# A change to a kernel

A Trainium2 kernel in Tile. Each change is traced through the code before it is run; then its result is given, and at the end why.

## The inputs

From the reference program:

~~~python
D_MODEL = 1024
BATCH = 1
SEQ = 2048
DEPTH = 1
DEC_BATCH = 1
DEC_SEQ = 64
PAST_LEN = 1024
CHUNK = 64
N_META = 16
EPS = 1e-6
F32 = jnp.float32
SSD_HEADS = 8
SSD_HEAD_DIM = 64
SSD_INNER = SSD_HEADS * SSD_HEAD_DIM
SSD_GROUPS = 2
SSD_STATE = 128
SSD_CONV = 4
SSD_CONV_DIM = SSD_INNER + 2 * SSD_GROUPS * SSD_STATE
SSD_IN = SSD_INNER + SSD_CONV_DIM + SSD_HEADS
RW_HEADS = 8
RW_HEAD_DIM = 64
RW_DIM = RW_HEADS * RW_HEAD_DIM
RW_DECAY_LORA = 64
RW_A_LORA = 64
RW_GATE_LORA = 128
RW_IN = 3 * RW_DIM + RW_DECAY_LORA + RW_A_LORA + RW_GATE_LORA
RW_GN_EPS = 64e-5
HG_HEADS = 4
HG_KEY = 128
HG_VAL = 128
HG_KDIM = HG_HEADS * HG_KEY
HG_VDIM = HG_HEADS * HG_VAL
HG_IN = 2 * HG_KDIM + 2 * HG_VDIM
D_MIX = SSD_INNER + RW_DIM + HG_VDIM
N_IN = SSD_IN + RW_IN + HG_IN
D_FF = -(-8 * D_MODEL // (3 * 256)) * 256
EXP_CLAMP = 60.0
kernel_name = 'hymba_ssd_rwkv7_hgrn2_stream_step'
~~~

The reference program's inputs, by name, type and shape:

~~~text
x_prompt: float32 [1, 2048, 1024]
x_sample: float32 [1, 64, 1024]
state_ssm: float32 [1, 1, 8, 64, 128]
state_conv: float32 [1, 1, 3, 1024]
state_rwkv: float32 [1, 1, 8, 64, 64]
state_shift: float32 [1, 1, 1792]
state_hgrn: float32 [1, 1, 4, 128, 128]
meta_tokens: float32 [16, 1024]
norm1_w: float32 [1, 1024]
w_in: float32 [1, 1024, 5384]
conv_w: float32 [1, 4, 1024]
conv_b: float32 [1, 1024]
dt_bias: float32 [1, 8]
a_log: float32 [1, 8]
d_skip: float32 [1, 8]
ssd_norm_w: float32 [1, 512]
rw_mu: float32 [1, 1792]
rw_w0: float32 [1, 512]
rw_w2: float32 [1, 64, 512]
rw_a0: float32 [1, 512]
rw_a2: float32 [1, 64, 512]
rw_g2: float32 [1, 128, 512]
rw_kk: float32 [1, 512]
rw_ka: float32 [1, 512]
rw_rk: float32 [1, 512]
rw_lnx_w: float32 [1, 512]
rw_lnx_b: float32 [1, 512]
hg_lb_logits: float32 [1, 512]
hg_norm_w: float32 [1, 512]
w_out: float32 [1, 1536, 1024]
norm2_w: float32 [1, 1024]
w_gate: float32 [1, 1024, 2816]
w_up: float32 [1, 1024, 2816]
w_down: float32 [1, 2816, 1024]
final_norm_w: float32 [1024]
~~~

## The kernel

This version passes the check below. Parts that the changes do not touch are left out, as marked.

~~~python
import math
from contextlib import ExitStack
import numpy as np
import concourse.bass as bass
import concourse.tile as tile
from concourse import mybir
F32 = mybir.dt.float32
F32R = mybir.dt.float32r
BF16 = mybir.dt.bfloat16
U8 = mybir.dt.uint8
AF = mybir.ActivationFunctionType
ALU = mybir.AluOpType
PSUM = bass.MemoryType.PSUM
DRAM = bass.MemoryType.DRAM
MUL, ADD, SUB, MAX, MIN = ALU.mult, ALU.add, ALU.subtract, ALU.max, ALU.min
P = 128
D = 1024
KD = D // P
DFF = 2816
NFF = DFF // P
NT = 17
LEN = [80] + [128] * 16
CHUNKS = [[0, 1, 2], [3, 4, 5], [6, 7, 8], [9, 10, 11], [12, 13, 14], [15, 16]]
BLOCKS = [[0, 1], [2, 3], [4, 5]]
EARLY = [[0, 1, 2], [3, 4, 5], [6, 7, 8]]
LATE = [[9, 10, 11, 12], [13, 14, 15, 16]]
GB, SB_ = 2, 3
RB, WB = 3, 5
HEAD = 4
EPS = 1e-6
CDEC = math.exp(-0.5)
CF = 2
GKS = 1
GLO = 3
URB = 6
RWX, HSX, HSD = 1.08, 1.03, 6.0
COL = 1 / 2360
AHEAD = 4
KOUT = [8, 9, 10, 11, 0, 1, 2, 3, 4, 5, 6, 7]
DB, UB = 1, 5
DSTEP = (-1, 2, 6, 9)
FW = 3
NH = 4
SWITCH = 18
PRE = 3
TAIL = 4
CW = 384
Z0, XBC0, DT0, RW0, HG0 = 0, 512, 1536, 1544, 3336
_CV = {}
_n = 0
for _name, _w in (
    ("convw", 32), ("convb", 8), ("ssdw", 4), ("mu", 14),
    ("kk", 4), ("ka", 4), ("rk", 4), ("lnw", 4), ("lnb", 4), ("lbl", 4), ("hgw", 4),
    ("shift0", 14), ("conv0", 24), ("wa0", 8), ("vmask", 1), ("smask", 1),
):
    _CV[_name] = (_n, _n + _w)
    _n += _w
NCV = _n
NCB = 24
def _bc(ap, dim, n):
    u = ap.unsqueeze(dim)
    shape = list(u.shape)
    shape[dim] = n
    return u.broadcast_to(shape)
def body(tc, A, O):
    nc = tc.nc
    V, S, G, T = nc.vector, nc.scalar, nc.gpsimd, nc.tensor
    sbs = BLOCKS
    last_tile = CHUNKS[sbs[-1][-1]][-1]
    es = ExitStack()
    def pool(st, name, bufs=1, **kw):
        return st.enter_context(tc.tile_pool(name=name, bufs=bufs, **kw))
    cst = pool(es, "cst")
    stA = ExitStack()
    mc = pool(stA, "mc", side="right")
    dram = pool(es, "scr", space=DRAM)
    uid = [0]
    def mk(p, shape, dt=F32, tag=None, bufs=None):
        uid[0] += 1
        kw = {} if bufs is None else {"bufs": bufs}
        return p.tile(list(shape), dt, tag=tag, name=f"{tag}_{uid[0]}", **kw)
    def const(name, shape, dt=F32, p=None):
        return (p or mc).tile(list(shape), dt, tag=name, name=name)
    def cload(name, shape, src=None, p=None):
        t = const(name, shape, p=p)
        nc.sync.dma_start(t, A[name] if src is None else src)
        return t
    def mm(out, lhsT, rhs, start, stop, more=False):
        return T.matmul(out, lhsT, rhs, start=start, stop=stop, skip_group_check=more)
    def in_turn(ins):
        for a, b in zip(ins, ins[1:]):
            tc.add_manual_dep(b.ins, a.ins.name, mybir.DependencyInfo(
                mybir.DependencyClass.NoSync, mybir.DependencyReason.DATA), reason="in turn")
    flat = lambda ap: ap.rearrange("p a b -> p (a b)")
    by = lambda ap, n: ap.rearrange("p (a b) -> p a b", b=n)
    h64 = lambda ap: by(ap, 64)
    ring = pool(es, "ring")
    gps = pool(es, "gps", space=PSUM)
    mx = pool(stA, "mx", side="right")
    mps = pool(stA, "mps", space=PSUM)
    dtp = pool(stA, "dtp", side="right")
    dst = mk(dtp, [P, CW], tag="dst", bufs=1)
    stX, stY, stE, stG = ExitStack(), ExitStack(), ExitStack(), ExitStack()
    gx = pool(stX, "gx", side="right")
    hp = [pool(stE, "h0", reuse_waits="tile"), pool(stG, "h1")]
    gp = pool(stG, "gp")
    hbuf = lambda i: [mk(hp[i], [P, KD, CW], F32R, tag=tag, bufs=1) for tag in ("hhi", "hlo")]
    def x_rows(t):
        if t == 0:
            return [(A["x_sample"], 0, 64), (A["meta"], 64, 16)]
        return [(A["x_prompt"][(t - 1) * P:t * P, :], 0, P)]
    def fetch(tiles):
        xs = []
        for t in tiles:
            xt = mk(gx, [P, D], tag="x", bufs=3)
            for src, r0, n in x_rows(t):
                nc.sync.dma_start(xt[r0:r0 + n], src)
            xs.append(xt)
        return xs
    def norm_rows(p, name, tag="nw"):
        w = mk(p, [P, D], tag=tag, bufs=1)
        nc.sync.dma_start(w, A[name].partition_broadcast(P))
        return w
    x0 = fetch(CHUNKS[sbs[0][0]][:1])
    nw1 = norm_rows(gx, "norm1")
    ident = cload("ident", [P, P], p=cst)
    cv = cload("cvec", [P, NCV])
    cb = cload("cbc", [P, NCB], A["cbc"].partition_broadcast(P))
    c = lambda n: cv[:, _CV[n][0]:_CV[n][1]]
    b4 = lambda ap: _bc(ap, 2, P)
    half = const("half", [P, 8], p=cst)
    G.memset(half, -0.5)
    epsk = const("epsk", [P, 1])
    G.memset(epsk, 1e-12)
    rmask = const("rmask", [P, 8, 64], BF16)
    G.memset(rmask, 1.0)
    G.memset(rmask[:, :, 0:1], 0.0)
    Pt = const("Pt", [P, 8, 65])
    G.memset(Pt[:, :, 0:1], 1.0)
    TT = const("TT", [P, 8, 64])
    G.memset(TT, 0.0)
    carry, scarry = const("carry", [P, 14]), const("scarry", [P, 14])
    ccarry, sccarry = const("ccarry", [P, 8, 3]), const("sccarry", [P, 8, 3])
    lb, oml, tmp4, mx4 = (const(n, [P, 4]) for n in ("lb", "oml", "tmp4", "mx4"))
    V.tensor_copy(mx4, c("lbl"))
    V.tensor_tensor(tmp4, c("lbl"), mx4, SUB)
    S.activation(tmp4, tmp4, AF.Exp)
    V.reciprocal(mx4, tmp4)
    V.tensor_tensor(tmp4, tmp4, mx4, MUL)
    V.tensor_tensor(lb, tmp4, tmp4, SUB)
    V.tensor_scalar(oml, lb, -1.0, 1.0, MUL, ADD)
    nea = const("nea", [P, 8])
    S.activation(nea, cb[:, 8:16], AF.Exp)
    V.tensor_scalar(nea, nea, -1.0, None, MUL)
    omu = const("omu", [P, 14])
    V.tensor_scalar(omu, c("mu"), -1.0, 1.0, MUL, ADD)
    cwh = const("cwh", [P, 40])
    V.tensor_scalar(cwh, cv[:, _CV["convw"][0]:_CV["convb"][1]], 0.5, None, MUL)
    kah = const("kah", [P, 4])
    V.tensor_scalar(kah, c("ka"), 0.5, None, MUL)
# ... lines 161 to 164 left out
    NG = {"rw": 14, "hg": 20, "ss": 12}
    scr = {(g, ci): dram.tile([P, len(CHUNKS[ci]), n, P], F32, tag=f"{g}{ci}", name=f"{g}{ci}")
           for g, n in NG.items() for ci in range(len(CHUNKS))}
    cscr = [dram.tile([len(ts), 8, P], F32, tag=f"cu{ci}", name=f"cu{ci}") for ci, ts in enumerate(CHUNKS)]
    yscr = [[dram.tile([P, 4, P], F32, tag=f"y{k}_{t}", name=f"y{k}_{t}") for t in range(NT)] for k in range(3)]
# ... lines 170 to 173 left out
    def load_unit(src):
# ... lines 175 to 180 left out
        raw = mk(ring, [P, 512], tag="raw", bufs=RB)
# ... lines 182 to 185 left out
        d = split[key] = dram.tile([P, 2, 512], F32, tag=f"w{units[0]}", name=f"w{units[0]}")
        nc.sync.dma_start(d, wt)
        return hi, lo
    def inv_rms(p, ss, n, w, mult, eps):
        V.tensor_scalar(ss[:n], ss[:n], mult, eps, MUL, ADD)
        rs = mk(p, [P, w], tag=f"rs{w}", bufs=2)
        G.tensor_tensor(rs[:n], ss[:n], half[:n, 0:w], ALU.pow)
        return rs
# ... lines 194 to 207 left out
    def transposed(h, k4, n, hi, lo, col, bank):
        pt = by(bank(), P)
        for k in range(4):
            T.transpose(pt[:, k, :n], h[:n, k * P:(k + 1) * P], ident[:n, :n])
        ho, lw = (x[:, 4 * k4:4 * k4 + 4, col:col + n] for x in (hi, lo))
        S.activation(ho, pt[:, :, :n], AF.Copy)
        V.tensor_tensor(lw, pt[:, :, :n], ho.bitcast(F32), SUB)
# ... lines 215 to 239 left out
        raw = mk(ring, [P, 512], tag="raw", bufs=RB)
# ... lines 241 to 251 left out
    class Chunk:
        def __init__(self, ci):
            self.ci, self.tiles = ci, CHUNKS[ci]
            self.lens = [LEN[t] for t in self.tiles]
            self.N = sum(self.lens)
            self.nt = len(self.tiles)
            self.offs = [sum(self.lens[:i]) for i in range(self.nt)]
            self.first = self.tiles[0] == 0
        def fetch(self):
            self.x = fetch(self.tiles)
# ... lines 262 to 271 left out
        def store(self, g, ct, st):
            d = scr[g, self.ci]
            if self.first:
                nc.sync.dma_start(d[:, 0, ct, 0:80], st[:, 0:80])
                nc.sync.dma_start(d[:, 1:, ct, :], by(st[:, 80:self.N], P))
            else:
                nc.sync.dma_start(d[:, :, ct, :], by(st[:, :self.N], P))
        def stage(self):
            return mk(gp, [P, CW], tag="stage", bufs=SB_)
        def rw(self, ct, ps):
            N = self.N
# ... lines 283 to 302 left out
        def hg(self, ct, ps):
            N = self.N
# ... lines 305 to 320 left out
        def rows(self, g, s0, w, fn):
            banks = yield from gemm_tm(w, self.hT, list(zip(self.offs, self.lens)))
            for j, (n, ps) in enumerate(zip(self.lens, banks)):
                for hf in range(2):
                    st = self.stage()[:, :256]
                    if n < P:
                        G.memset(st[64:], 0.0)
                    fn(st[:n], ps[:n, 256 * hf:256 * hf + 256])
                    nc.sync.dma_start(scr[g, self.ci][:, j, s0 + 2 * hf:s0 + 2 * hf + 2, :], by(st, P))
        def v(self):
            return self.rows("hg", 8, A["w_v"], lambda st, ps: S.activation(st, ps, AF.Copy))
        def z(self):
            def gate(st, ps):
                S.activation(st, ps, AF.Tanh, scale=0.5)
                V.scalar_tensor_tensor(st, st, 1.0, ps, ADD, MUL)
            return self.rows("ss", 8, A["w_z"], gate)
        def xb(self, ct, ps):
            N = self.N
            raw = mk(gp, [P, CW + 8], tag="graw", bufs=GB)
            if self.first:
                M = N + 3
                G.tensor_copy(raw[:, 0:3], by(c("conv0"), 3)[:, ct, :])
                G.memset(raw[:, 67:70], 0.0)
                S.activation(raw[:, 3:67], ps[:, 0:64], AF.Copy)
                S.activation(raw[:, 70:3 + M], ps[:, 64:N], AF.Copy)
                G.tensor_copy(sccarry[:, ct, :], raw[:, 64:67])
            else:
                M = N
                G.tensor_copy(raw[:, 0:3], ccarry[:, ct, :])
                S.activation(raw[:, 3:3 + N], ps[:, :N], AF.Copy)
            G.tensor_copy(ccarry[:, ct, :], raw[:, M:M + 3])
            cvt = mk(gp, [P, CW + 8], tag="gcv", bufs=GB)
            tap = lambda j: cwh[:, 8 * j + ct:8 * j + ct + 1]
            S.activation(cvt[:, :M], raw[:, 3:3 + M], AF.Identity, scale=tap(3), bias=tap(4))
            for j in range(3):
                V.scalar_tensor_tensor(cvt[:, :M], raw[:, j:j + M], tap(j), cvt[:, :M], MUL, ADD)
            st = self.stage()
            if self.first:
                S.activation(st[:, 0:64], cvt[:, 0:64], AF.Tanh)
                S.activation(st[:, 64:N], cvt[:, 67:M], AF.Tanh)
                V.scalar_tensor_tensor(st[:, 0:64], st[:, 0:64], 1.0, cvt[:, 0:64], ADD, MUL)
                V.scalar_tensor_tensor(st[:, 64:N], st[:, 64:N], 1.0, cvt[:, 67:M], ADD, MUL)
            else:
                S.activation(st[:, :N], cvt[:, :N], AF.Tanh)
                V.scalar_tensor_tensor(st[:, :N], st[:, :N], 1.0, cvt[:, :N], ADD, MUL)
            self.store("ss", ct, st)
        def dt(self, ps):
            N, nt = self.N, self.nt
            q0 = 32 * (self.ci % 2)
            st, idq = dst[q0:q0 + 16], ident[q0:q0 + 16, q0:q0 + 16]
            S.activation(st[:, :N], ps[:16, :N], AF.Copy)
            yield
            pt = by(gbank()[:, :48], 16)
            for j in range(nt):
                n, o = self.lens[j], self.offs[j]
                T.transpose(pt[:n, j, :], st[:, o:o + n], idq)
            sm = lambda tag: mk(gp, [P, 3, 8], tag=tag, bufs=1)[:, :nt]
            dx, ax, u, u2, pl = sm("dx"), sm("ax"), sm("du"), sm("du2"), sm("pl")
            bias = _bc(cb[:, 0:8], 1, nt)
            if self.first:
                G.memset(dx, 0.0)
                V.tensor_tensor(dx[:80, 0, :], pt[:80, 0, 0:8], cb[:80, 0:8], ADD)
                V.tensor_tensor(dx[:, 1:, :], pt[:, 1:nt, 0:8], bias[:, 1:], ADD)
                V.tensor_tensor(dx[:80, 0, :], pt[:80, 0, 8:16], dx[:80, 0, :], ADD)
                V.tensor_tensor(dx[:, 1:, :], pt[:, 1:nt, 8:16], dx[:, 1:, :], ADD)
            else:
                V.tensor_tensor(dx, pt[:, :nt, 0:8], bias, ADD)
                V.tensor_tensor(dx, pt[:, :nt, 8:16], dx, ADD)
            V.scalar_tensor_tensor(ax, dx, -1.0, dx, MUL, MAX)
            S.activation(ax, ax, AF.Exp, scale=-1.0)
            V.tensor_scalar(u, ax, 2.0, None, ADD)
            V.reciprocal(u, u)
            V.tensor_tensor(u, u, ax, MUL)
            V.tensor_tensor(u2, u, u, MUL)
            V.tensor_scalar(pl, u2, 1.0 / 15.0, None, MUL)
            for k in (13, 11, 9, 7, 5, 3):
                V.scalar_tensor_tensor(pl, pl, 1.0 / k, u2, ADD, MUL)
            V.scalar_tensor_tensor(pl, pl, 1.0, u, ADD, MUL)
            V.tensor_scalar(dx, dx, 0.0, None, MAX)
            res = mk(dtp, [P, 2, 3, 8], tag="dt", bufs=4)
            V.scalar_tensor_tensor(res[:, 0, :nt], pl, 2.0, dx, MUL, ADD)
            if self.first:
                V.tensor_scalar(res[:, 0, 0], res[:, 0, 0], c("vmask"), None, MUL)
            la = res[:, 1]
            V.tensor_tensor(la[:, :nt], res[:, 0, :nt], _bc(nea, 1, nt), MUL)
            j0 = 1 if self.first else 0
            yield
            p1 = gbank()[:, 0:72].rearrange("p (a j h) -> p a j h", a=3, h=8)
            mm(flat(p1[:, 0, j0:nt]), triu, flat(la[:, j0:nt]), True, True)
            mm(flat(p1[:, 1, j0:nt]), ones, flat(la[:, j0:nt]), True, True)
            if self.first:
                mm(p1[:, 0, 0], triu0, la[:, 0], True, True)
                mm(p1[:, 1, 0], blk1, la[:, 0], True, True)
                mm(p1[:, 2, 0], ones[0:64, :], la[0:64, 0], True, True)
            cu = mk(dtp, [P, 3, 8], tag="cu", bufs=4)
            ex = mk(dtp, [P, 3, 3, 8], tag="ex", bufs=4)
            V.tensor_copy(cu[:, :nt], p1[:, 0, :nt])
            V.tensor_copy(ex[:, 0, :nt], p1[:, 0, :nt])
            V.tensor_tensor(ex[:, 1, :nt], p1[:, 1, :nt], cu[:, :nt], SUB)
            V.tensor_copy(ex[:, 2, j0:nt], p1[:, 1, j0:nt])
            if self.first:
                V.tensor_copy(ex[:, 2, 0], p1[:, 2, 0])
            S.activation(ex[:, :, :nt], ex[:, :, :nt], AF.Exp)
            if self.first:
                V.tensor_scalar(ex[:, 0, 0], ex[:, 0, 0], c("smask"), None, MUL)
            yield
            pt = gbank()
            for j in range(nt):
                T.transpose(pt[:8, j * P:(j + 1) * P], cu[:, j], ident)
            S.activation(st[:8, :nt * P], pt[:8, :nt * P], AF.Copy)
            nc.sync.dma_start(cscr[self.ci].rearrange("j h i -> h j i"), by(st[:8, :nt * P], P))
            self.dtres, self.cu, self.ex = res, cu, ex
    chunk = {ci: Chunk(ci) for ci in sum(sbs, [])}
    first = chunk[sbs[0][0]]
    first.x = x0 + fetch(first.tiles[1:])
    def g1(cis, fn, w, cts, after=None):
        for ct in cts:
            banks = yield from gemm_cm(w[ct], [(chunk[ci].hT, chunk[ci].N) for ci in cis])
            for ci, ps in zip(cis, banks):
                getattr(chunk[ci], fn)(ct, ps)
            if after:
                after(ct)
    CB_ = 2
    cbank = lambda: mk(mps, [P, 512], tag="c", bufs=CB_)
    hbank = lambda: mk(mps, [P, 512], tag="h", bufs=1)
    ur = lambda: mk(mx, [P, 512], tag="ur", bufs=URB)
    us = lambda: mk(mx, [P, 512], tag="us", bufs=UB)
    b4k = lambda: mk(mx, [P, 1024], tag="b4k", bufs=3)
    def head_sums(x, y, s):
        V.tensor_tensor(s, x, y, MUL)
        hi, lo = ur().bitcast(F32R), ur().bitcast(F32R)
        S.activation(hi, s, AF.Copy)
        V.tensor_tensor(lo, s, hi.bitcast(F32), SUB)
        yield 2.0
        ps = cbank()
        mm(ps, blk1r, hi, True, False)
        mm(ps, blk1r, lo, False, True)
        return ps
    def rw_mixer(t):
        ci, j = where[t]
        n = LEN[t]
        rin = mk(mx, [P, 14, P], tag="rin", bufs=1)
        if t == 0:
            G.memset(rin[:, :, 80:], 0.0)
        nc.sync.dma_start(rin[:, :, :n], scr["rw", ci][:, j, :, :n])
        yield 8.0
        rv, kv, vt = rin[:, 0:4], rin[:, 4:8], rin[:, 8:12]
        S.activation(rin[0:64, 12], rin[0:64, 12], AF.Tanh)
        sg = mk(mx, [P, P], tag="sg", bufs=1)
        S.activation(sg, rin[:, 13], AF.Tanh, scale=0.5)
        V.tensor_scalar(sg, sg, 0.5, 0.5, MUL, ADD)
        yield 1.0
        pw, pa = cbank(), cbank()
        in_turn([mm(o[:, p * P:(p + 1) * P], wa2[r, p * P:(p + 1) * P], rin[r, 12], True, True)
                 for p in range(4) for r, o in ((slice(64, 128), pa), (slice(0, 64), pw))])
        cum = ur()
        for p in range(4):
            S.activation(by(cum, P)[:, p], by(pw, P)[:, p], AF.Tanh, scale=0.5, bias=wab[:, p:p + 1])
        V.tensor_scalar(cum, cum, 0.5, 0.5, MUL, ADD)
        if t == 0:
            G.memset(by(cum, P)[:, :, 80:], 0.0)
        a = by(ur(), P)
        for p in range(4):
            S.activation(a[:, p], by(pa, P)[:, p], AF.Tanh, scale=0.5, bias=wab[:, 4 + p:5 + p])
        yield 2.5
        V.tensor_tensor_scan(cum, flat(rmask), cum, 0.0, MUL, ADD)
        S.activation(Pt[:, :, 1:65], h64(cum), AF.Exp, scale=-CDEC)
        S.activation(cum, cum, AF.Exp, scale=CDEC)
        yield 1.0
        pi = h64(cum)
        kk = by(ur(), P)
        V.tensor_tensor(kk, kv, b4(c("kk")), MUL)
        kp = by(ur(), P)
        pss = yield from head_sums(flat(kk), flat(kk), flat(kp))
        S.activation(flat(kp), pss, AF.Ln, bias=epsk)
        S.activation(flat(kp), flat(kp), AF.Exp, scale=-0.5)
        yield 1.5
        V.tensor_tensor(kk, kk, kp, MUL)
        V.scalar_tensor_tensor(kp, a, -1.0, b4(kah), ADD, MUL)
        V.scalar_tensor_tensor(kp, kp, 1.0, kv, ADD, MUL)
        bv = mk(mx, [P, 4, P], tag="bv", bufs=1)
        V.tensor_tensor(bv, rv, b4(c("rk")), MUL)
        psb = yield from head_sums(flat(bv), flat(kp), flat(bv))
        V.tensor_tensor(bv, by(psb, P), vt, MUL)
        V.tensor_tensor(bv, bv, b4(c("lnb")), ADD)
        yield 1.5
        ptv = Pt.rearrange("p (a c) q -> p a c q", c=2)
        v5 = lambda ap: ap.rearrange("p a (c q) -> p a c q", q=64)
        V.tensor_tensor(v5(rv), v5(rv), ptv[:, :, :, 1:65], MUL)
        V.scalar_tensor_tensor(v5(kv), v5(kk), -1.0, ptv[:, :, :, 0:64], MUL, MUL)
        V.scalar_tensor_tensor(kk, a, 1.0, kk, ADD, MUL)
        BK = b4k().rearrange("p (a b c) -> p a b c", b=2, c=64)
        V.scalar_tensor_tensor(BK[:, :, 0, :], h64(flat(kk)), 0.5, pi, MUL, MUL)
        V.tensor_tensor(BK[:, :, 1, :], h64(flat(kp)), pi, MUL)
        yield 4.0
        L = mk(mx, [P, 2, 8, P], tag="L", bufs=1)
        for p2 in range(2):
            pb = cbank(), cbank()
            ins = []
            for i in range(4):
                p, cc = 2 * p2 + i // 2, i % 2
                for e in (1, 0):
                    r = slice(64 * e, 64 * e + 64)
                    ins.append(mm(pb[e][:, i * P:(i + 1) * P], flat(BK[r, 2 * p + cc, :, :]),
                                  rin[r, p:8:4, 64 * cc:64 * cc + 64], True, True))
            in_turn(ins)
            for e in range(2):
                V.tensor_tensor(L[:, e, 4 * p2:4 * p2 + 4, :], by(pb[e], P), _bc(rwmask, 1, 4), MUL)
            yield 2.0
        psc = dram.tile([2, 2, 8, 32, 32], F32, tag="psc", name=f"psc{t}", bufs=2)
        for d in range(2):
            for e in range(2):
                nc.sync.dma_start(psc[d, e].rearrange("q i t -> i q t"),
                            L[32 * d:32 * d + 32, e, :, RWA + 32 * d:RWA + 32 * d + 32])
        bk3 = BK.rearrange("p a b c -> p a (b c)")
        V.tensor_tensor(bk3, bk3, Pt[:, :, 64:65].broadcast_to([P, 8, P]), MUL)
        pc = mk(mx, [P, 8], tag="pc", bufs=1)
        V.tensor_copy(pc, Pt[:, :, 64])
        yield 2.0
        Up = b4k().rearrange("p (a b) -> p a b", b=32)
        Xp = mk(mx, [P, 8, 32], tag="Xp", bufs=1)
        tp = mk(mx, [P, 128], tag="tp", bufs=1)
        for g in range(4):
            nc.sync.dma_start(flat(Up[32 * g:32 * g + 32]), psc.rearrange("d e q i t -> (d e q) (i t)"))
        G.tensor_copy(Xp, xinit)
        tbk = by(b4k(), P)
        for q in range(2):
            pb = cbank()
            for i in range(4):
                T.transpose(pb[:, i * P:(i + 1) * P], flat(BK[:, 4 * q + i]), ident)
            S.activation(tbk[:, 4 * q:4 * q + 4, :], by(pb, P), AF.Copy)
            yield 1.0
        Z = b4k().rearrange("p (c h q) -> p c h q", c=2, q=64)
        G.memset(Z[0:64], 0.0)
        pv = cbank()
        for p in range(4):
            T.transpose(pv[:, p * P:(p + 1) * P], vt[:, p], ident)
        for cc in range(2):
            S.activation(flat(Z[64:128, cc]), pv[64 * cc:64 * cc + 64, :], AF.Copy)
        for q in range(31):
            m, w = q // 4 + 1, 31 - q
            tv = by(tp[:, 0:m * w], w)
            V.tensor_tensor(tv, _bc(Xp[:, 0:m, q], 2, w), _bc(Up[:, q, q + 1:32], 1, m), MUL)
            V.tensor_tensor(Xp[:, 0:m, q + 1:32], Xp[:, 0:m, q + 1:32], tv, ADD)
            if q % 4 == 3:
                yield 3.5
        yield 1.0
        psx = dram.tile([32, 32, 32], F32, tag="psx", name=f"psx{t}", bufs=2)
        for g in range(4):
            nc.sync.dma_start(psx.rearrange("q (m g) t -> g q m t", g=4)[g], Xp[32 * g:32 * g + 32])
        for d in range(2):
            for e in range(2):
                q0, r = 16 * d + 8 * e, slice(64 * e + 32 * d, 64 * e + 32 * d + 32)
                nc.sync.dma_start(TT[r, :, 32 * d:32 * d + 32], psx[q0:q0 + 8].rearrange("q i t -> i q t"))
        XA, XT = ur(), ur()
        nc.sync.dma_start(by(XA[0:32], 32), psx[0:16].rearrange("q i t -> i q t"))
        yield 6.0
        V.transpose(XT[0:32], XA[0:32])
        yield 1.0
        py = cbank()
        up = [slice(64 * e, 64 * e + 32) for e in range(2)]
        dn = [slice(64 * e + 32, 64 * e + 64) for e in range(2)]
        for q in range(8):
            for e in range(2):
                mm(py[dn[e], q * 32:(q + 1) * 32], L[0:32, e, q, RWA + 32:RWA + 64], by(XT[0:32], 32)[:, 8 * e + q], True, True)
        V.tensor_copy(XA[dn[0], 0:256], py[dn[0], 0:256])
        S.activation(XA[dn[1], 0:256], py[dn[1], 0:256], AF.Copy)
        yield 1.0
        px = cbank()
        for q in range(8):
            for e in range(2):
                mm(px[up[e], q * 32:(q + 1) * 32], XA[dn[e], q * 32:(q + 1) * 32], TT[dn[e], q, 32:64], True, True)
        V.tensor_copy(TT[up[0], :, 32:64], by(px[up[0], 0:256], 32))
        S.activation(TT[up[1], :, 32:64], by(px[up[1], 0:256], 32), AF.Copy)
        yield 1.0
        half_ = [slice(64 * e, 64 * e + 64) for e in range(2)]
        hd = [(p, e) for p in range(4) for e in range(2)]
        zc = lambda cc, p, e: Z[:, cc, 2 * p + e, :]
        before = []
        for cc in range(2):
            if t == 0 and cc == 1:
                state[0] = mk(mx, [P, 4, P], tag="Srw", bufs=3)
                G.memset(state[0], 0.0)
            Srw = state[0]
            before.append(Srw)
            pr = cbank()
            o = lambda p, e: pr[half_[e], p * 64:(p + 1) * 64]
            for p, e in hd:
                mm(o(p, e), kv[half_[e], p, half_[cc]], Srw[half_[e], p, half_[e]], p == 0, False)
            for p, e in hd:
                mm(o(p, e), L[:, e, 2 * p + cc, RWA:RWA + 64], zc(cc, p, e), False, p == 3)
            new = state[0] = mk(mx, [P, 4, P], tag="Srw", bufs=3)
            G.tensor_tensor(new, Srw, _bc(pc[:, cc:8:2], 2, P), MUL)
            RH = ur()
            V.tensor_copy(RH[:, 0:128], pr[:, 0:128])
            S.activation(RH[:, 128:256], pr[:, 128:256], AF.Copy)
            yield 1.0
            pz = cbank()
            o = lambda p, e: pz[half_[e], p * 64:(p + 1) * 64]
            for p, e in hd:
                mm(o(p, e), TT[half_[e], 2 * p + cc, :], RH[half_[e], p * 64:(p + 1) * 64], True, True)
            V.tensor_copy(Z[0:64, cc, 0:8:2, :], h64(pz[0:64, 0:256]))
            S.activation(Z[0:64, cc, 1:8:2, :], h64(pz[64:128, 0:256]), AF.Copy)
            yield 1.0
            pd = cbank()
            o = lambda p, e: pd[half_[e], p * 64:(p + 1) * 64]
            ins = [mm(o(p, e), tbk[:, 2 * p + cc, half_[e]], zc(cc, p, e), True, True) for p, e in hd]
            for e in range(2):
                r = half_[e]
                V.tensor_tensor(new[r, :, r], h64(pd[r, 0:256]), new[r, :, r], ADD)
            if t == 0 and cc == 0:
                for e in range(2):
                    r = half_[e]
                    G.dma_start(O["s_rwkv"][r], new[r, :, r])
            yield 1.0
        po = mk(mps, [P, 512], tag="po", bufs=1)
        in_turn(ins[-1:] + [mm(po[half_[cc], p * P:(p + 1) * P], rv[:, p, half_[cc]], before[cc][:, p, :], p == 0, False)
                            for p in range(4) for cc in range(2)] + [
            mm(po[half_[cc], h * 64:(h + 1) * 64], L[:, h % 2, h // 2 * 2 + cc, 64 - RWA:128 - RWA], Z[:, cc, h, :], False, h == 7)
            for h in range(8) for cc in range(2)])
        yield 1.0
        if t == last_tile:
            for e in range(2):
                r = half_[e]
                G.dma_start(O["p_rwkv"][r], state[0][r, :, r])
        streams.append(Stream(rw_tail(t, po, sg, bv), RWX))
    def rw_tail(t, po, sg, bv):
        of = ur()
        os_ = h64(of)
        S.activation(of, po, AF.Copy)
        stt = mk(mx, [P, 8, 6], tag="bst", bufs=1)
        ag = mk(mx, [P, 8, 2], tag="bag", bufs=1)
        for h in range(8):
            V.bn_stats(stt[:, h, :], os_[:, h, :])
        for h in range(8):
            V.bn_aggr(ag[:, h, :], stt[:, h, :])
        rs, rs2 = mk(mx, [P, 8], tag="rs8", bufs=1), mk(mx, [P, 8], tag="rs8b", bufs=1)
        V.tensor_scalar(rs, ag[:, :, 1], 64e-5, None, ADD)
        G.tensor_tensor(rs2, rs, half, ALU.pow)
        V.tensor_tensor(os_, os_, ag[:, :, 0:1].broadcast_to([P, 8, 64]), SUB)
        V.tensor_tensor(os_, os_, _bc(rs2, 2, 64), MUL)
        yield 6.0
        ptr = by(cbank(), P)
        for p in range(4):
            T.transpose(ptr[:, p, :], of[:, p * P:(p + 1) * P], ident)
        pg = by(cbank(), P)
        for p in range(4):
            mm(pg[:, p, :], g2[:, p * P:(p + 1) * P], sg, True, True)
        ys = by(ur(), P)
        V.tensor_tensor(ys, ptr, b4(c("lnw")), MUL)
        V.tensor_tensor(ys, ys, bv, ADD)
        V.tensor_tensor(ys, pg, ys, MUL)
        G.dma_start(yscr[1][t], ys)
        done.add((1, t))
        yield 0.0
    def hg_mixer(t):
        ci, j = where[t]
        n = LEN[t]
        hin = mk(mx, [P, 20, P], tag="hin", bufs=1)
        src = scr["hg", ci][:, j]
        if t == 0:
            G.memset(hin[:, 0:4, 80:], 0.0)
            G.memset(hin[:, 4:8, 80:], 1.0)
            G.memset(hin[:, 12:20, 80:], 0.0)
            for a, b, m in ((0, 8, n), (8, 12, P), (12, 20, n)):
                nc.sync.dma_start(hin[:, a:b, :m], src[:, a:b, :m])
        else:
            nc.sync.dma_start(hin, src)
        Q, F, vi, gate, K = (hin[:, 4 * i:4 * i + 4] for i in range(5))
        yield
        At = mk(mx, [P, 4, P], tag="At", bufs=1)
        def key_sums(x, y, s, hi, lo):
            shape = list(x.shape)
            s_, n = s, s.shape[1]
            if len(shape) == 4:
                s_ = s.rearrange("p (g a b) -> p g a b", a=2, b=2)
            elif len(shape) == 3:
                s_ = s.rearrange("p (a b) -> p a b", b=shape[2])
            V.tensor_tensor(s_, x, y, MUL)
            hi, lo = hi.bitcast(F32R), lo.bitcast(F32R)
            S.activation(hi, s, AF.Copy)
            (G if GKS else V).tensor_tensor(lo, s, hi.bitcast(F32), SUB)
            yield
            pb = hbank()[:, :n]
            mm(pb, onesr, hi, True, False)
            mm(pb, onesr, lo, False, True)
            return pb
        p0 = yield from key_sums(K, Q, flat(At), us(), us())
        V.tensor_tensor(At, by(p0, P), _bc(ident, 1, 4), MUL)
        V.tensor_tensor(Q, Q, F, MUL)
        yield
        tot = F
        b = 1
        while b <= 64:
            if b < 64 or t != 0:
                if b == 1:
                    kq = [x.rearrange("p h (m two) -> p h m two", two=2) for x in (K, Q, At)]
                    s1, hl1 = us(), us()
                    p1 = yield from key_sums(kq[0][:, :, :, 0], kq[1][:, :, :, 1], s1[:, 0:256], hl1[:, 0:256], hl1[:, 256:512])
                    mk1 = hgm[:, 0, :].rearrange("p (m two) -> p m two", two=2)[:, :, 1]
                    V.copy_predicated(kq[2][:, :, :, 1], _bc(mk1, 1, 4), by(p1, 64))
                elif b == 2:
                    kq = [x.rearrange("p h (m four) -> p (h m) four", four=4) for x in (K, Q)]
                    p2 = yield from key_sums(_bc(kq[0][:, :, 0:2], 3, 2), _bc(kq[1][:, :, 2:4], 2, 2), us(), us(), us())
                    p2 = p2.rearrange("p (h m a b) -> p h m a b", h=4, a=2, b=2)
                    a4 = At.rearrange("p h (m four) -> p h m four", four=4)
                    for jj in range(2):
                        mk2 = hgm[:, 1 + jj, :].rearrange("p (m four) -> p m four", four=4)
                        for h in range(4):
                            V.copy_predicated(a4[:, h, :, 2:4], mk2[:, :, 2:4], p2[:, h, :, jj, :])
                elif b <= 8:
                    pl = by(hbank(), P)
                    for h in range(4):
                        mm(pl[:, h, :], K[:, h, :], Q[:, h, :], True, True)
                    if b < 8:
                        V.copy_predicated(At, _bc(hgm[:, 3, :], 1, 4), pl)
                else:
                    for h in range(4):
                        for r0 in range(0, P, 2 * b):
                            mm(pl[r0:r0 + b, h, r0 + b:r0 + 2 * b], K[:, h, r0:r0 + b], Q[:, h, r0 + b:r0 + 2 * b], True, True)
                nb = 64 // b
                qv = Q.rearrange("p h (n two b) -> p (h n) two b", two=2, b=b)
                kv = K.rearrange("p h (n two b) -> p (h n) two b", two=2, b=b)
                tv = tot.rearrange("p h (n two) -> p (h n) two", two=2)
                V.tensor_tensor(qv[:, :, 1, :], qv[:, :, 1, :], tv[:, :, 0:1].broadcast_to([P, 4 * nb, b]), MUL)
                V.tensor_tensor(kv[:, :, 0, :], kv[:, :, 0, :], tv[:, :, 1:2].broadcast_to([P, 4 * nb, b]), MUL)
                nt_ = mk(mx, [P, 4, nb], tag=f"tot{nb}", bufs=1)
                V.tensor_tensor(flat(nt_), tv[:, :, 0], tv[:, :, 1], MUL)
                tot = nt_
                if b < 8:
                    yield
            b *= 2
        V.copy_predicated(At, _bc(hgm[:, 4 if t else 5, :], 1, 4), pl)
        yield
        pk = hbank()
        for h in range(4):
            T.transpose(pk[:, h * P:(h + 1) * P], K[:, h, :], ident)
        Kt = F
        S.activation(flat(Kt), pk, AF.Copy)
        if t == 0:
            G.memset(Q[:, :, 64:], 0.0)
        yield
        po = hbank()
        for h in range(4):
            o = po[:, h * P:(h + 1) * P]
            mm(o, At[:, h, :], vi[:, h], True, False)
            mm(o, Q[:, h, :], Shg[:, h, :], False, True)
        ss = mk(mx, [P, 4], tag="hss", bufs=1)
        yt = Q
        S.activation(flat(yt), po, AF.Copy)
        for h in range(4):
            S.activation(At[:, h], yt[:, h], AF.Square, accum_out=ss[:, h:h + 1])
        rs = inv_rms(mx, ss, P, 4, 1.0 / P, EPS)
        yield
        segs = [(0, P, tot[:, :, 0:1])] if t else [(0, 64, tot[:, :, 0:1]), (64, P, None)]
        for si, (r0, r1, tt) in enumerate(segs):
            pd = by(hbank(), P)
            for h in range(4):
                mm(pd[:, h, :], Kt[r0:r1, h, :], vi[r0:r1, h], True, True)
            if tt is not None:
                V.tensor_tensor(Shg, Shg, tt.broadcast_to([P, 4, P]), MUL)
                V.tensor_tensor(Shg, pd, Shg, ADD)
            else:
                V.tensor_copy(Shg, pd)
            if t == 0 and si == 0:
                G.dma_start(O["s_hgrn"].rearrange("h k v -> k h v"), Shg)
        if t == last_tile:
            G.dma_start(O["p_hgrn"].rearrange("h k v -> k h v"), Shg)
        for h in range(4):
            S.activation(yt[:, h], yt[:, h], AF.Copy, scale=rs[:, h:h + 1])
        yield
        pt = by(hbank(), P)
        for h in range(4):
            T.transpose(pt[:, h, :], yt[:, h], ident)
        V.tensor_tensor(gate, gate, b4(hgwh), MUL)
        V.tensor_tensor(K, pt, gate, MUL)
        G.dma_start(yscr[2][t], K)
        done.add((2, t))
    def ss_mixer(t):
        ci, j = where[t]
        n = LEN[t]
        sin = mk(mx, [P, 12, P], tag="sin", bufs=1)
        src = scr["ss", ci][:, j]
        if t == 0:
            G.memset(sin[:, 0:8, 80:], 0.0)
            nc.sync.dma_start(sin[:, 0:8, :n], src[:, 0:8, :n])
            nc.sync.dma_start(sin[:, 8:12], src[:, 8:12])
        else:
            nc.sync.dma_start(sin, src)
        x, Bm, Cm, z = sin[:, 0:4], sin[:, 4:6], sin[:, 6:8], sin[:, 8:12]
        ch = chunk[ci]
        dt, cu = ch.dtres[:, 0, j], ch.cu[:, j]
        ex = [ch.ex[:, i, j] for i in range(3)]
        sm = lambda tag, w=8: mk(mx, [P, w], tag=tag, bufs=1)
        tri = triu if t else triu0
        dec = mk(mx, [P, 8, P], tag="dec", bufs=DB)
        nc.sync.dma_start(flat(dec), cscr[ci][j:j + 1].rearrange("o h i -> o (h i)").partition_broadcast(P))
        for h in range(8):
            S.activation(dec[:, h, :], dec[:, h, :], AF.Relu, scale=-1.0, bias=cu[:, h:h + 1])
        S.activation(dec, dec, AF.Exp, scale=-1.0)
        M2 = [dec[:, 0:4], dec[:, 4:8]]
        yield
        pcb = hbank()
        for g in range(2):
            mm(pcb[:, g * P:(g + 1) * P], Bm[:, g], Cm[:, g], True, True)
        for g in range(2):
            T.transpose(pcb[:, 256 + g * P:256 + (g + 1) * P], Bm[:, g], ident)
        cB_ = us()
        cbm = by(cB_[:, 0:256], P)
        V.tensor_tensor(cbm, by(pcb[:, 0:256], P), _bc(tri, 1, 2), MUL)
        Bt = cB_[:, 256:512]
        S.activation(Bt, pcb[:, 256:512], AF.Copy)
        for g in range(2):
            V.tensor_tensor(M2[g], M2[g], _bc(cbm[:, g, :], 1, 4), MUL)
        yield
        px = hbank()
        for q in range(4):
            T.transpose(px[:, q * P:(q + 1) * P], x[:, q], ident)
        xdt = flat(x)
        V.tensor_tensor(h64(xdt), h64(px), _bc(dt, 2, 64), MUL)
        yb = us()
        V.tensor_tensor(h64(yb), h64(px), _bc(cb[:, 16:24], 2, 64), MUL)
        xw = us()
        V.tensor_tensor(h64(xw), h64(xdt), _bc(ex[1], 2, 64), MUL)
        yield
        pY = hbank()
        for h in range(8):
            for r in (slice(0, 64), slice(64, 128)):
                mm(pY[r, h * 64:(h + 1) * 64], M2[h // 4][:, h % 4, r], xdt[:, h * 64:(h + 1) * 64], True, True)
        V.tensor_tensor(yb, pY, yb, ADD)
        yield
        pI = hbank()
        for g in range(2):
            mm(pI[:, g * 256:(g + 1) * 256], Cm[:, g], Sss[:, g * 256:(g + 1) * 256], True, True)
        yi = flat(M2[0])
        V.tensor_tensor(h64(yi), h64(pI), _bc(ex[0], 2, 64), MUL)
        V.tensor_tensor(yb, yb, yi, ADD)
        yield
        segs = [(0, P, True)] if t else [(0, 64, True), (64, P, False)]
        for si, (r0, r1, carry_) in enumerate(segs):
            pS = hbank()
            for g in range(2):
                mm(pS[:, g * 256:(g + 1) * 256], Bt[r0:r1, g * P:(g + 1) * P], xw[r0:r1, g * 256:(g + 1) * 256], True, True)
            if carry_:
                V.tensor_tensor(h64(Sss), h64(Sss), _bc(ex[2], 2, 64), MUL)
                V.tensor_tensor(Sss, pS, Sss, ADD)
            else:
                V.tensor_copy(Sss, pS)
            if t == 0 and si == 0:
                G.dma_start(O["s_ssm"], Sss)
        if t == last_tile:
            G.dma_start(O["p_ssm"], Sss)
        yield
        V.tensor_tensor(yb, flat(z), yb, MUL)
        ss = sm("sss", 2)
        for g in range(2):
            S.activation(yi[:, g * 256:(g + 1) * 256], yb[:, g * 256:(g + 1) * 256], AF.Square, accum_out=ss[:, g:g + 1])
        rs = inv_rms(mx, ss, P, 2, 1.0 / 256, 4 * EPS)
        for g in range(2):
            S.activation(yb[:, g * 256:(g + 1) * 256], yb[:, g * 256:(g + 1) * 256], AF.Copy, scale=rs[:, g:g + 1])
        yield
        pt = by(hbank(), P)
        for q in range(4):
            T.transpose(pt[:, q, :], yb[:, q * P:(q + 1) * P], ident)
        ys = M2[1]
        V.tensor_tensor(ys, pt, b4(c("ssdw")), MUL)
        G.dma_start(yscr[0][t], ys)
        done.add((0, t))
    def hs_mixer(t):
        live = [hg_mixer(t), ss_mixer(t)]
        while live:
            live = [g for g in live if next(g, g) is not g]
            yield HSD
    streams, done = [], set()
    ready = {"rw": [], "hs": []}
    now = [0.0]
    class Stream:
        def __init__(self, gen, scale):
            self.gen, self.scale, self.t, self.live = gen, scale, now[0], True
        def step(self):
            d = next(self.gen, None)
            if d is None:
                self.live = False
            else:
                self.t = max(self.t, now[0] - 1.0) + d * self.scale
    def mixers(kind, fn):
        for t in range(last_tile + 1):
            while t not in ready[kind]:
                yield 0.5
            yield from fn(t)
    def weave(*gens):
        gens = list(gens)
        while gens:
            for g in list(gens):
                d = next(g, None)
                if d is None:
                    gens.remove(g)
                else:
                    yield d
    def flow(gen):
        for cost in gen:
            now[0] += cost
            for s in list(streams):
                while s.live and s.t <= now[0]:
                    s.step()
            streams[:] = [s for s in streams if s.live]
    def drain(keys):
        while not all(k in done for k in keys):
            for s in list(streams):
                s.step()
            streams[:] = [s for s in streams if s.live]
    ALLY = lambda tiles: [(k, t) for k in range(3) for t in tiles]
    RWA = 64
    flow(first.load())
    triu = cload("triu", [P, P])
    triu0 = cload("triu0", [P, P])
    wa2 = cload("wa2", [P, 512])
    g2 = cload("g2", [P, 512])
    hgm = const("hgm", [P, 6, P], U8)
    raw8 = by(mk(mx, [P, 1024], tag="b4k", bufs=3), P)
    nc.sync.dma_start(raw8[:, 0:6], A["hgmask"])
    nc.sync.dma_start(raw8[:, 6], A["blk1"])
# ... lines 943 to 978 left out
            def after(ct):
                if ct in DSTEP:
                    for d in dts:
                        next(d, None)
# ... lines 983 to 1009 left out
    def squares(p, xt, n, hf, s2):
        dump = mk(p, [P, 512], tag="w2k", bufs=4)
        S.activation(dump[:n], xt[:, hf * 512:hf * 512 + 512], AF.Square, accum_out=s2[:n, hf:hf + 1])
# ... lines 1013 to 1024 left out
    class Ffn:
        def __init__(self, tiles):
            self.tiles, self.W = tiles, FW * P
            self.due = self.ya = None
            self.nt = len(tiles)
            self.lens = [P if t else 64 for t in tiles]
            self.N = sum(self.lens)
            self.offs = [sum(self.lens[:i]) for i in range(self.nt)]
        def w2k(self):
            return mk(self.fp, [P, 512], tag="w2k", bufs=4)
        def hl(self, p, tag, n, bufs=1):
            return [mk(p, [P, n, self.W], F32R, tag=tag + x, bufs=bufs) for x in ("hi", "lo")]
        def rows(self, m, hl, k0, yr=None):
            for i, t in enumerate(self.tiles):
                yr = yr or mk(yp[0], [P, 4, P], tag="yr", bufs=2)
                nc.sync.dma_start(yr, yscr[m][t])
                hi, lo = (x[:, k0:k0 + 4, i * P:i * P + P] for x in hl)
                S.activation(hi, yr, AF.Copy)
                V.tensor_tensor(lo, yr, hi.bitcast(F32), SUB)
                yr = None
        def start(self):
            yr = mk(yp[0], [P, 4, P], tag="yr", bufs=2)
            self.y3 = self.hl(yp[0], "y3", 4)
            self.rows(2, self.y3, 0, yr)
        def more_rows(self):
            self.ya = hbuf(0)
            for m in range(2):
                self.rows(m, self.ya, 4 * m)
# ... lines 1053 to 1059 left out
            def residual():
                self.acc = mk(fp, [P, self.nt, D], tag="acc", bufs=1)
                for i, t in enumerate(tiles):
                    nc.sync.dma_start(self.acc[:self.lens[i], i, :], x_rows(t)[0][0])
                return self.acc
            def scaled(i):
                hs[i] = self.w2k(), self.w2k()
                rms_scaled(fp, acc[:, i, :], self.lens[i], nw, hs[i], s2[i])
            def add(i):
                n = self.lens[i]
                V.tensor_tensor(acc[:n, i, cs], banks[i][:n], acc[:n, i, cs], ADD)
            def mms(i, k, wh, wl):
                yh, yl = (ya[0][:, k], ya[1][:, k]) if k < 8 else (y3[0][:, k - 8], y3[1][:, k - 8])
                ti = slice(i * P, i * P + P)
                mm(banks[i], yh[:, ti], wh, k == KOUT[0], False)
                mm(banks[i], yh[:, ti], wl, False, False)
                mm(banks[i], yl[:, ti], wh, False, k == KOUT[-1])
# ... lines 1077 to 1112 left out
        def ffn(self, fa, fb):
            NS = slice(0, self.N)
# ... lines 1115 to 1129 left out
        def rest(self):
            f0, mhi, mlo = self.due
            fw = norm_rows(self.fp, "fw")
            wds = [self.down_units(f0, hf) for hf in range(2)]
            for i in range(self.nt):
                for hf in range(2):
                    self.down_tile(i, hf, mhi, mlo, wds[hf])
                    yield 3 * CF * 512 * COL
                self.final(i, fw)
        def down(self, f0, mhi, mlo):
            for hf in range(2):
                wds = self.down_units(f0, hf)
                for i in range(self.nt):
                    self.down_tile(i, hf, mhi, mlo, wds)
                    yield 3 * CF * 512 * COL
        def down_units(self, f0, hf):
            return [load_unit(A["w_down"][f * P:(f + 1) * P, hf * 512:hf * 512 + 512]) for f in range(f0, f0 + CF)]
# ... lines 1147 to 1155 left out
        def final(self, i, fw):
            t, n = self.tiles[i], self.lens[i]
            final_norm(self.fp, self.acc[:n, i, :], t, n, fw, G)
# ... lines 1159 to 1161 left out
    def first_rows():
        yp.append(pool(stY, "fy", side="right", reuse_waits="tile"))
        drain(ALLY(EARLY[0]))
        fs[0].start()
# ... lines 1166 to 1181 left out
    def t_sums(key, q, queue):
        def ld(n):
            r = mk(ring, [P, 512], tag="raw", bufs=RB)
            queue.dma_start(r, q[n])
            return r
        def st(n, r):
            d = tdram[key, n] = dram.tile([P, 512], F32, tag=f"{key}{n}", name=f"{key}{n}")
            G.dma_start(d, r)
# ... lines 1190 to 1200 left out
    def quarters(key, kk):
        if key in ("w_gate", "w_up"):
            return [A[key][2 * kk + f][:, h * 512:h * 512 + 512] for h in range(2) for f in range(2)]
        if key == "wo":
            k = kk // 2 * 4 + kk % 2
            return [A["w_out"][d, k + 2 * h] for h in range(2) for d in range(2)]
        return [A["w_down"][(2 * kk + h) * P:(2 * kk + h + 1) * P, d * 512:d * 512 + 512] for h in range(2) for d in range(2)]
    def prep_sums():
        for key, kks in (("wo", (4, 5, 0, 1, 2, 3)), ("w_gate", range(PRE)), ("w_up", range(PRE))):
            for kk in kks:
                t_sums(f"{key}{kk}", quarters(key, kk), nc.sync)
                yield 35.0
    def parts(raw):
        wt = mk(ring, [P, 2, 512], F32, tag="w", bufs=WB)
        hi, lo = wt[:, 0].bitcast(F32R), wt[:, 1].bitcast(F32R)
        S.activation(hi, raw, AF.Copy)
        V.tensor_tensor(lo, raw, wt[:, 0], SUB)
        return hi, lo
    def b_part(key, kk, n):
        if n[0] == "b":
            return load_unit(quarters(key, kk)[("b11", "b12", "b21", "b22").index(n)])
        raw = mk(ring, [P, 512], tag="raw", bufs=RB)
        nc.sync.dma_start(raw, tdram[f"{key}{kk}", n])
        return parts(raw)
    PRODS = [("a11", "b11", 0, True, (0, 0)), ("s3", "t3", 1, True, (1, 1)), ("s2", "t2", 0, False, (1, 0)),
# ... lines 1226 to 1235 left out
            def mms(j, kk, op, wu):
                (ah, al), (wh, wl) = op, wu
                js = slice(j * P, j * P + P)
                mm(ps[j], ah[:, js], wh, fresh and kk == order[0], False, not fresh)
                mm(ps[j], ah[:, js], wl, False, False, not fresh)
                mm(ps[j], al[:, js], wh, False, kk == order[-1], not fresh)
# ... lines 1242 to 1263 left out
    def op_tile(tag="op"):
        if tag == "op":
            opn[0] += 1
            p, tag, bufs = (lq, "op", 3) if opn[0] % 4 else (lqx, "opx", 1)
        else:
            p, bufs = lqa, 3
        o = mk(p, [P, 2, 4, 512], F32, tag=tag, bufs=bufs)
        return o[:, 0].bitcast(F32R), o[:, 1].bitcast(F32R)
    def to_parts(hi, lo, src):
        S.activation(hi, src, AF.Copy)
        V.tensor_tensor(lo, src, hi.bitcast(F32), SUB)
    tile_of = lambda h, j: LATE[h][j]
    xs2 = [[dram.tile([P, D], F32, tag=f"xs{h}{j}", name=f"xs{h}{j}") for j in range(NH)] for h in range(2)]
    streams += [Stream(mixers("rw", rw_mixer), RWX), Stream(mixers("hs", hs_mixer), HSX)]
    flow(projection())
    stG.close()
# ... lines 1280 to 1328 left out
    def scaled(h, j):
        hs[h, j] = [mk(lo_, [P, 512], tag="w2k", bufs=4) for _ in range(2)]
        rms_scaled(lo_, acc[h][j], P, nw, hs[h, j])
        G.dma_start(xs2[h][j], acc[h][j])
    def turned(h, j, k4):
        pt = by(ybank(), P)
        for k in range(4):
            T.transpose(pt[:, k, :], hs[h, j][k4][:, k * P:(k + 1) * P], ident)
        return pt
    hop = {}
    def second_rows(a):
        if a == "s1":
            for j in range(2):
                scaled(1, j)
# ... lines 1343 to 1378 left out
    msc = {(n, g): dram.tile([P, 4, 512], F32, tag=f"m{n}{g}", name=f"m{n}{g}") for n, *_ in PRODS for g in range(3)}
    def columns(key, i):
        q = dict(zip(("b11", "b12", "b21", "b22"), quarters(key, i)))
        raw = {}
# ... lines 1383 to 1392 left out
        def prod(ps, a, b, first=True):
            hi, lo = parts(raw[b]) if b in raw else b_part(key, i, b)
            ah, al = hop[a]
            for k in range(4):
                wh, wl = (x[:, k * P:(k + 1) * P] for x in (hi, lo))
                mm(ps, wh, ah[:, k], first and k == 0, False, not first)
                mm(ps, wh, al[:, k], False, False, not first)
                mm(ps, wl, ah[:, k], False, k == 3, not first)
        def copy(tag, ps, bufs):
            r = mk(lc if tag[1] == "2" else lp, [P, 512], tag=tag, bufs=bufs)
            with tc.high_priority() if i < PRE else ExitStack():
                S.activation(r, ps, AF.Copy)
            return r
# ... lines 1406 to 1443 left out
        def __init__(self, i):
            self.i, self.gens, self.out = i, [columns("w_gate", i), columns("w_up", i)], [None, None]
        def step(self):
            for n, g in enumerate(self.gens):
                try:
                    next(g)
                except StopIteration as e:
                    self.out[n] = e.value
# ... lines 1452 to 1484 left out
    def m_group(name, kks):
        n = len(kks)
        hi, lo = op_tile()
        for a in range(0, n, 2):
            w = min(2, n - a)
            raw = mk(lm, [P, 2, 512], tag="mraw", bufs=3)
            nc.sync.dma_start(raw[:, :w], msc[name, kks[0] // 4][:, a:a + w])
            to_parts(hi[:, a:a + w], lo[:, a:a + w], raw[:, :w])
        return [(hi[:, i], lo[:, i]) for i in range(n)]
    ahead_ = m_group("a11", range(4))
    sq = [mk(l2, [P, 2], tag="sq", bufs=NH) for _ in range(NH)]
    def rows_done(a):
        for j in range(NH):
            if a == "s1":
                final_norm(l2, acc[1][j], tile_of(1, j), P, fw, G)
            elif a == "a12":
                squares(l2, acc[0][j], P, 0, sq[j])
# ... lines 1502 to 1511 left out
def _chan(a):
    a = a.reshape(-1, a.shape[-1] // P, P)
    return a.transpose(2, 0, 1).reshape(P, -1)
def _cm_units(w, cols):
    w = w[:, cols[0]:cols[1]]
    n = w.shape[1] // P
    return np.ascontiguousarray(w.reshape(KD, P, n, P).transpose(2, 1, 0, 3).reshape(n, P, KD * P))
def _tm_units(w, ku, kt=KD):
    n = w.shape[1]
    return np.ascontiguousarray(w.reshape(kt // ku, ku, P, n).transpose(0, 2, 1, 3).reshape(kt // ku, P, ku * n))
def prep(inp):
    g = {k: np.asarray(v) for k, v in inp.items()}
    f4 = np.float32
    A = {}
# ... lines 1526 to 1573 left out
OUTS = {
# ... lines 1575 to 1578 left out
def post(r):
    def states(p):
        ssm = r[p + "_ssm"].reshape(P, 8, 64).transpose(1, 2, 0)
        conv = r[p + "_conv"].transpose(2, 1, 0).reshape(3, 1024)
        rw = r[p + "_rwkv"].reshape(2, 64, 4, 64).transpose(2, 0, 3, 1).reshape(8, 64, 64)
        sh = r[p + "_shift"].transpose(1, 0).reshape(1792)
        return tuple(np.ascontiguousarray(a)[None, None] for a in (ssm, conv, rw, sh, r[p + "_hgrn"]))
    return (r["y_prompt"][None], r["y_sample"][None]) + states("p") + states("s")
def kernel(**inputs):
# ... lines 1588 to 1591 left out
    A = {n: nc.dram_tensor("in_" + n, a.shape, mybir.dt.from_np(a.dtype), kind="ExternalInput").ap()
         for n, a in arrays.items()}
    O = {n: nc.dram_tensor("out_" + n, s, F32, kind="ExternalOutput").ap() for n, s in OUTS.items()}
# ... lines 1595 to 1599 left out
~~~

## The check

Each version is built for the chip and then run in the instruction-level simulator with its race detector on. The run must end, and the outputs must be finite and agree with the reference within bounds. A version can fail by a data race, a semaphore race, a deadlock, NaN or inf, wrong values, a read of memory that it has not written, or a refusal by the build. The simulator fills memory that was never written with NaN and refuses most reads of bytes that still belong to an earlier tile. Tile gives a tile its slot at its first write; tiles of one tag take their slots in the order in which the code first writes them, while other ready work may be reordered; a deadlock over slots is found when the kernel is built. The race detector takes semaphore waits and drains, with what follows from them, as order. Queue order serves between TensorE's matmuls and transposes, except in the row-tile case below; on another engine it does not order a compute instruction's write after an earlier compute instruction's read, whatever the distance. It also counts as data races, when nothing orders them, two engines on one PSUM bank and 32-partition quadrant, reads included; two matmuls from different row tiles of one tiling mode into one bank and quadrant; and two Pool instructions in which different Q7 cores both read or both write the same 16 partitions, the cores being counted from each operand's start partition. A wait on an engine's compute instruction covers its earlier compute instructions. Most reads of SBUF or PSUM bytes last written under another tensor's name are refused, padding included.

## Change 1, to the kernel above

~~~diff
--- before.py
+++ after.py
@@ -33,7 +33,7 @@
 GKS = 1
 GLO = 3
 URB = 6
-RWX, HSX, HSD = 1.08, 1.03, 6.0
+RWX, HSX, HSD = 1.06, 1.03, 5.6
 COL = 1 / 2360
 AHEAD = 4
 KOUT = [8, 9, 10, 11, 0, 1, 2, 3, 4, 5, 6, 7]
@@ -463,7 +463,7 @@
         if t == 0:
             G.memset(rin[:, :, 80:], 0.0)
         nc.sync.dma_start(rin[:, :, :n], scr["rw", ci][:, j, :, :n])
-        yield 8.0
+        yield 10.0
         rv, kv, vt = rin[:, 0:4], rin[:, 4:8], rin[:, 8:12]
         S.activation(rin[0:64, 12], rin[0:64, 12], AF.Tanh)
         sg = mk(mx, [P, P], tag="sg", bufs=1)
@@ -557,13 +557,14 @@
             T.transpose(pv[:, p * P:(p + 1) * P], vt[:, p], ident)
         for cc in range(2):
             S.activation(flat(Z[64:128, cc]), pv[64 * cc:64 * cc + 64, :], AF.Copy)
+        yield 3.5
         for q in range(31):
             m, w = q // 4 + 1, 31 - q
             tv = by(tp[:, 0:m * w], w)
             V.tensor_tensor(tv, _bc(Xp[:, 0:m, q], 2, w), _bc(Up[:, q, q + 1:32], 1, m), MUL)
             V.tensor_tensor(Xp[:, 0:m, q + 1:32], Xp[:, 0:m, q + 1:32], tv, ADD)
             if q % 4 == 3:
-                yield 3.5
+                yield 3.0
         yield 1.0
         psx = dram.tile([32, 32, 32], F32, tag="psx", name=f"psx{t}", bufs=2)
         for g in range(4):
@@ -574,7 +575,7 @@
                 nc.sync.dma_start(TT[r, :, 32 * d:32 * d + 32], psx[q0:q0 + 8].rearrange("q i t -> i q t"))
         XA, XT = ur(), ur()
         nc.sync.dma_start(by(XA[0:32], 32), psx[0:16].rearrange("q i t -> i q t"))
-        yield 6.0
+        yield 7.0
         V.transpose(XT[0:32], XA[0:32])
         yield 1.0
         py = cbank()
@@ -688,6 +689,7 @@
             nc.sync.dma_start(hin, src)
         Q, F, vi, gate, K = (hin[:, 4 * i:4 * i + 4] for i in range(5))
         yield
+        yield
         At = mk(mx, [P, 4, P], tag="At", bufs=1)
         def key_sums(x, y, s, hi, lo):
             shape = list(x.shape)
@@ -815,6 +817,7 @@
         tri = triu if t else triu0
         dec = mk(mx, [P, 8, P], tag="dec", bufs=DB)
         nc.sync.dma_start(flat(dec), cscr[ci][j:j + 1].rearrange("o h i -> o (h i)").partition_broadcast(P))
+        yield
         for h in range(8):
             S.activation(dec[:, h, :], dec[:, h, :], AF.Relu, scale=-1.0, bias=cu[:, h:h + 1])
         S.activation(dec, dec, AF.Exp, scale=-1.0)
~~~

### Trace

1. Hunks in order.
 - Constants: RWX 1.08→1.06, HSD 6.0→5.6. These only scale `Stream.t` and the costs yielded by `hs_mixer`.
 - `rw_mixer`, after the `rin` load: `yield 8.0`→`10.0`. `rin` has one slot.
 - Before the 31-trip solve: new `yield 3.5`. `Up`, `tbk`, `Z` (tag b4k, 3 slots) and `Xp` are live across it.
 - Inside the solve: 3.5→3.0.
 - After the `XA` load: 6.0→7.0. Two `ur` slots are live.
 - `hg_mixer`: a second bare yield after the `hin` load.
 - `ss_mixer`: a yield between the `dec` load and its Relu reads.
 No operand, shape, index or wait is altered. Only the order of tracing can change.

2. Pace of rw. The old yields for one tile are 31.5 up to the solve, 7 × 3.5 = 24.5 in it (q = 3, 7, …, 27), then 1 + 6 + 1 + 1 + 1 + 6 + 1 = 17. The sum is 73, and 73 × 1.08 = 78.8. The new sum is 73 + 2 + 3.5 − 3.5 + 1 = 76, and 76 × 1.06 = 80.6.

3. Pace of hs. `hg_mixer` had 12 yields: 1 first, 1 in the first `key_sums`, 1 after Q·F, 2 for b=1, 2 for b=2, 1 for b=4, and 4 after the loop. With the ending round there are 13 rounds, 13 × 6 × 1.03 = 80.3. Now there are 14 rounds, 14 × 5.6 × 1.03 = 80.8. The two streams come closer in pace; neither runs away from `ready`, since `while t not in ready[kind]` still holds them.

4. Does the order of hg against ss change on the shared tags "h" (one slot) and "us" (5 slots)? Old round 1: hg loads, ss loads `dec` and applies Relu/Exp. Round 2: hg takes `us(), us()` for `p0`, ss takes `pcb`. New round 1: both load. Round 2: hg resumes with nothing, ss does Relu/Exp. Round 3 equals old round 2. A middle round such as old 5 becomes new 6 on both sides. ss ends one round later, as does hg. Hence every `hbank()` and `us()` keeps its relative order; no new slot cycle arises there.

5. Does a handle go stale over the new ss yield? `dt`, `cu`, `ex` are taken before it from `ch`, and the first `dec` read remains after the broadcast DMA that fills all of `dec`. `dec` has DB = 1 slot, but `hs_mixer(t+1)` is entered only when `live` is empty. `Q, F, vi, gate, K` likewise stay local to the generator. Closed.

6. The new yield before the solve. At that point b4k holds BK, whose last reads are the `tbk` transposes, plus Up, tbk and Z: four tiles for three slots. Z needs BK released, and all BK reads are traced before `Z = b4k()`. No other stream takes b4k while mixers run. `Xp` comes from `G.tensor_copy(Xp, xinit)` and `Up` from four DMAs covering 128 partitions, both before the yield. The solve's first trip reads `Xp[:, 0:1, 0]` and `Up[:, 0, 1:32]`; q = 15 has m = 4, w = 16, and q = 30 has m = 8, w = 1: unchanged.

7. Can `rw_tail` now cross the next tile's `sg`, `bv`, `po` or `ur` writes badly? The mixer appends the tail, loads the next `rin` and yields; its next step is at least now − 1 + 10.6, formerly now − 1 + 8.64. The tail's second part comes 6.36 after its first, formerly 6.48. So the tail's `mm(pg…, sg)` moves earlier relative to the next `sg` write: more margin. With a coarse flow cost the mixer could still go first, less easily than before.

8. `drain` ignores costs and steps every stream once a round. Between the append and `sg` there is still one yield, so the tail meets the same mixer steps. The new solve yield lies far after the tail's three steps. The point at which `drain` begins depends on left-out `projection` and `early`; no guess is made.

9. PSUM and races. The `in_turn` chains are intact, and the new yields fall between whole bank uses: `pv` is fully copied into Z before the yield, `XA` has no bank open. The Trainium skill's PSUM page makes two engines on one bank and quadrant a collision; tags "c", "h" and "po" remain separate banks, and Tile still derives the waits from the accesses.

10. `cu`, `dt`, `ex` have 4 slots against 6 chunks, so a slower mixer could be passed by chunk 4's `dt`. hs is 0.5% slower in total, and a late release only delays that write. A cycle is not shown by any printed line.

11. Weighing: no fault found. The riskiest new access is the Relu read of `dec` after the added yield; the full broadcast DMA into `dec` and the paired hg yield close it. A residual slot cycle through unseen drain points is the main doubt. Forecast: the version should pass.

Verdict before the run: it passes the check (chance of passing: 90 in 100).

### Result

The version passed the check. It also gave the right result on a Trainium2 chip.

## Why change 1 passed

A near version deadlocked:

~~~text
DeadlockException: Deadlock detected!
Tile dec_826_6179 (needed by I-6180, InstDMACopy from kernel.py::819) is waiting for a slot of tag 'dec' of pool 'mx' (bufs=1); all of that tag's slots are held by dec_655_4925.
Tile hin_824_6175 (needed by I-6176, InstDMACopy from kernel.py::689) is waiting for a slot of tag 'hin' of pool 'mx' (bufs=1); all of that tag's slots are held by hin_653_4914.
Tile us_733_5388 (needed by I-5391, InstTensorTensor from kernel.py::704) is waiting for a slot of tag 'us' of pool 'mx' (bufs=5); all of that tag's slots are held by us_702_5183, us_712_5243, us_713_5245, us_731_5386, us_732_5387.
[cut]
~~~

From that version to this one:

~~~diff
--- before.py
+++ after.py
@@ -819,5 +819,4 @@
         nc.sync.dma_start(flat(dec), cscr[ci][j:j + 1].rearrange("o h i -> o (h i)").partition_broadcast(P))
         yield
-        yield
         for h in range(8):
             S.activation(dec[:, h, :], dec[:, h, :], AF.Relu, scale=-1.0, bias=cu[:, h:h + 1])
~~~

`hg_mixer` and `ss_mixer` share tag "us" (5 slots) and tag "h" (one slot), and `hs_mixer` steps them in turn. The change gives each one bare `yield`, so from round 3 their relative order is the old one. In round 7 hg traces the three `us()` of the `b == 2` `key_sums`. `cB_`, `yb` and `xw` are still live, so `s` and `hi` fill the tag, and `lo` waits for a slot. In that same round ss traces `pS = hbank()`. Its matmuls are the last reads of `Bt` and `xw`, and they come before hg's `pb` for p2 in round 8. So slots come free for `lo`.

The near version had one more ss `yield`. Then pS is traced in round 8, after hg's `pb = hbank()[:, :n]`. That `pb` needs `lo`, `lo` needs a slot freed by pS, and pS must follow `pb` in tag "h". The message fits: us_733 waits at the `(G if GKS else V).tensor_tensor(lo` line. Likely the holders us_731 and us_732 are `s` and `hi`, and us_702, us_712 and us_713 are `cB_`, `yb` and `xw`; the message does not name them so. The waits on dec_826 and hin_824 are later loads behind held slots. The first-write order per tag is the check's stated rule; the slot counts are the code's.

The trace in hindsight. The forecast was right. Step 4 decided it: the two added yields pair off, so "every `hbank()` and `us()` keeps its relative order". It does not show the cycle that a one-round slip would make. Step 11 ranks wrongly: "The riskiest new access is the Relu read of `dec`"; the near run broke at the `b == 2` `lo` in tag "us", against pS in tag "h". Step 1 is loose where it says "Two `ur` slots are live" after the `XA` load: `XT` is first written by `V.transpose` after that yield, so of the pair only `XA` has a slot there; nothing rests on it. The recounted sums hold: 73 and 76 of rw yields, 13 and 14 hs rounds. Steps 8 and 10 left open drain points and chunk slots in left-out lines; the pass settles them for this version.

To carry over. When a bare yield is added to one of two generators stepped in turn that share slot tags, list the first writes of every shared tag round by round, and check that no tile waits for a slot freed only by work queued behind its own reader in another tag.
